# Two-layer mixer network followed by retention and dilated attention blocks

A Trainium2 kernel in raw Bass, and a series of changes to it. Each change is traced through the code, then its result is given.

The activations stay transposed in `hT`, and each projection is a chain of TensorE matmuls in which `product3` forms three products of operands split into high and low parts. Python code records steps on one `Engine` object per queue. Each signalled step returns a (semaphore, count) token that later steps name as a wait, and `barrier` makes the four compute engines wait for one another's last tokens. Weights stream over the sync queue into four raw slots, with three split slots for the tiles that are split, and eight PSUM banks rotate through `Banks` together with the tokens of their last readers. SBUF scratch sits at fixed offsets from `XN`, `MID` and `TEMPS`, and successive stages place their own buffers over the same bytes.

## The inputs

The reference program's inputs, by name, type and shape:

~~~text
x: float32 [1, 256, 1024]
c: float32 [1, 1024]
ctx: float32 [1, 256, 1024]
c_ctx: float32 [1024]
ada_w: float32 [2, 1024, 9216]
ada_b: float32 [2, 9216]
norm_ffn1: float32 [2, 1024]
norm_mix: float32 [2, 1024]
norm_ffn2: float32 [2, 1024]
ffn1_w_in: float32 [2, 1024, 5632]
ffn1_w_out: float32 [2, 2816, 1024]
ffn2_w_in: float32 [2, 1024, 5632]
ffn2_w_out: float32 [2, 2816, 1024]
mix_w_out: float32 [2, 1024, 1024]
even_w_in: float32 [1, 1024, 2592]
gla_gate_w: float32 [1, 2, 16, 384]
gla_gate_b: float32 [1, 2, 384]
gla_norm: float32 [1, 128]
odd_w_in: float32 [1, 1024, 3072]
conv_w: float32 [1, 3, 256]
conv_b: float32 [1, 256]
lambda_q1: float32 [1, 64]
lambda_k1: float32 [1, 64]
lambda_q2: float32 [1, 64]
lambda_k2: float32 [1, 64]
diff_norm: float32 [1, 128]
final_norm: float32 [1024]
ret_w_in_2: float32 [1, 1024, 6144]
ret_w_out_2: float32 [1, 2048, 1024]
attn_w_in_2: float32 [1, 1024, 9216]
attn_w_out_2: float32 [1, 1024, 1024]
rel_bias_2: float32 [48, 32]
ffn_w_up_2: float32 [2, 1024, 5632]
ffn_w_down_2: float32 [2, 2816, 1024]
ln_gain_2: float32 [2, 2, 1024]
ln_bias_2: float32 [2, 2, 1024]
~~~

## The kernel

This version passes the check below. Parts that the changes do not touch are left out, as marked.

~~~python
import math
from contextlib import ExitStack
import numpy as np
import concourse.bass as bass
from concourse import mybir
P = 128
F32 = mybir.dt.float32
F32R = mybir.dt.float32r
ALU = mybir.AluOpType
ACT = mybir.ActivationFunctionType
AX = mybir.AxisListType.X
D = 1024
KC = D // P
T = 256
TB = T // P
FFN = 2816
FC = FFN // P
HALVES = ((0, 12), (12, 10))
EPS_RMS = 1e-6
EPS_LN = 1e-5
MODS = 9
GLA_HEADS, GLA_DK, GLA_DV, GLA_CHUNK, GLA_TAU = 6, 64, 128, 64, 16.0
NCH = 2 * T // GLA_CHUNK
DIFF_HEADS, HD = 6, 64
LAM_INIT = 0.8 - 0.6 * math.exp(-0.3)
RET_HEADS, RET_DK, RET_DV = 4, 256, 512
ATT_HEADS, ATT_GROUPS = 16, 3
DILATED = ((128, 1), (512, 4), (2048, 16))
NUM_BUCKETS, MAX_DISTANCE = 32, 2048
ALPHA = 4 ** 0.25
NEG = -1e30
SMALL = [("cond", 2 * KC), ("ada_b", 2 * MODS * KC), ("norm_ffn1", 2 * KC), ("norm_mix", 2 * KC),
# ... lines 33 to 35 left out
SMALL_AT = {}
# ... lines 37 to 40 left out
SMALL_N = _at
XN, MID, TEMPS, WORK = 0, 32768, 90496, 106880
UNIT = 2048
NRAW, NSPLIT = 4, 3
class Engine:
    def __init__(self, sem):
        self.sem, self.count, self.steps, self.first = sem, 0, [], []
    def do(self, op, *after, signal=True):
        waits = [t for t in (*self.first, *after) if t is not None]
        self.first = []
        self.steps.append([waits, op, signal])
        if signal:
            self.count += 1
            return (self.sem, self.count)
        return None
    def last(self):
        if not self.steps:
            return None
        if not self.steps[-1][2]:
            self.steps[-1][2] = True
            self.count += 1
        return (self.sem, self.count)
# ... lines 63 to 76 left out
    def __init__(self, tiles):
        self.tiles, self.order, self.readers = tiles, list(range(len(tiles))), [()] * len(tiles)
    def take(self):
        b = self.order.pop(0)
        return b, self.tiles[b], self.readers[b]
    def free(self, b, *readers):
        self.readers[b] = readers
        self.order.append(b)
class Unit:
    pass
class Recorder:
    def __init__(self, hi, lo, raw):
        self.plan, self.tiles = [], (hi, lo, raw)
    def take(self, w, k0, kn, c0, cn, split=True):
        self.plan.append((w, k0, kn, c0, cn, split))
        u = Unit()
        u.hi, u.lo, u.raw = (t[:, 0, 0:kn * cn].rearrange("p (k c) -> p k c", k=kn) for t in self.tiles)
        u.ready = ()
        return u
    def done(self, unit, token):
        pass
class Weights:
    def __init__(self, plan, hi, lo, raw, sync, sems, act, dve, pool):
        self.plan, self.hi, self.lo, self.raw = plan, hi, lo, raw
        self.sync, self.sems, self.act, self.dve, self.pool = sync, sems, act, dve, pool
        self.loaded = self.split = self.taken = 0
        self.raw_free = [()] * NRAW
        self.split_free = [()] * NSPLIT
        self.split_slot = 0
        self.units = []
    def load_tile(self):
# ... lines 108 to 113 left out
        src = w[k0 * P:(k0 + kn) * P, c0:c0 + cn].rearrange("(k p) c -> p k c", p=P)
        self.sync.do(lambda e: e.dma_start(u.raw, src).then_inc(self.sems[slot], 16), *self.raw_free[slot], signal=False)
        u.loaded = (self.sems[slot], 16 * (i // NRAW + 1))
        u.ready = (u.loaded,)
# ... lines 118 to 151 left out
    def take(self, w, k0, kn, c0, cn, split=True):
        self.pump()
        u = self.units[self.taken]
        assert self.taken < self.split and self.plan[self.taken][1:] == (k0, kn, c0, cn, split)
        self.taken += 1
        return u
    def done(self, u, token):
        if u.is_split:
            self.split_free[u.split_slot] = (token,)
        else:
            self.raw_free[u.slot] = (token,)
        self.pump()
class Program:
    def __init__(self, nc, io, handles, engines, stream):
        self.nc, self.io, self.h = nc, io, handles
        self.pe, self.act_e, self.dve, self.pool, self.sync = engines
        self.w = stream
        self.banks = Banks(handles["psum"])
        self.ada_next = 0
        self.loads = 0
        self.mod_ready = {}
    def mm(self, out, lhsT, rhs, start, stop, *after, signal=False, loose=False):
        return self.pe.do(lambda e: e.matmul(out, lhsT, rhs, start=start, stop=stop,
                                             skip_group_check=loose), *after, signal=signal)
    def transpose(self, out, in_, *after, signal=False):
        ident = self.h["ident"]
        return self.pe.do(lambda e: e.transpose(out, in_, ident[:, :]), *after, signal=signal)
    def act(self, out, in_, func, *after, scale=1.0, bias=0.0, accum=None):
        if accum is None:
            return self.act_e.do(lambda e: e.activation(out, in_, func, bias=bias, scale=scale), *after)
        return self.act_e.do(lambda e: e.activation(out, in_, func, bias=bias, scale=scale,
                                                    accum_out=accum), *after)
    def tt(self, out, a, b, op, *after, eng=None):
        return (eng or self.dve).do(lambda e: e.tensor_tensor(out, a, b, op), *after)
    def ts(self, out, a, s1, s2, op0, op1, *after, eng=None):
        if s2 is None:
            return (eng or self.dve).do(lambda e: e.tensor_scalar(out, a, s1, None, op0), *after)
        return (eng or self.dve).do(lambda e: e.tensor_scalar(out, a, s1, s2, op0, op1), *after)
    def stt(self, out, a, s, b, op0, op1, *after):
        return self.dve.do(lambda e: e.scalar_tensor_tensor(out, a, s, b, op0, op1), *after)
    def scan(self, out, keep, a, *after):
        return self.dve.do(lambda e: e.tensor_tensor_scan(out, keep, a, 0.0, ALU.mult, ALU.add), *after)
    def recip(self, out, a, *after):
        return self.dve.do(lambda e: e.reciprocal(out, a), *after)
    def rmax(self, out, a, *after):
        return self.dve.do(lambda e: e.tensor_reduce(out, a, AX, ALU.max, negate=True), *after)
    def copy(self, out, a, *after):
        return self.dve.do(lambda e: e.tensor_copy(out, a), *after)
    def load(self, dst, src, *after):
        sem = self.h["load_sems"][self.loads]
        self.loads += 1
        self.sync.do(lambda e: e.dma_start(dst, src).then_inc(sem, 16), *after, signal=False)
        return (sem, 16)
    def place(self, name, at, shape, dtype=F32):
        key = (name, at)
        if key not in self.h["placed"]:
            self.h["placed"][key] = self.nc.alloc_sbuf_tensor_at(name, shape, dtype, offset=self.h["work"] + at)
        return self.h["placed"][key]
    def barrier(self):
        tokens = [e.last() for e in (self.pe, self.act_e, self.dve, self.pool)]
        for e in (self.pe, self.act_e, self.dve, self.pool):
            e.first = list(tokens)
        return tokens
    def small(self, name, a=0, b=None):
        s, e = SMALL_AT[name]
        return self.h["small"][:, s + a:(e if b is None else s + b)]
    def product3(self, out, a_hi, a_lo, b_hi, b_lo, start, stop, *after, signal=False):
        self.mm(out, a_hi, b_hi, start, False, *after)
        self.mm(out, a_hi, b_lo, False, False)
        return self.mm(out, a_lo, b_hi, False, stop, signal=signal)
    def project(self, u, c, x, n, bank, after, ks=range(KC), k0=0, start=True, stop=True, cols=0):
        ks = list(ks)
        for i, k in enumerate(ks):
            t = self.product3(bank[:, 0:n], u.hi[:, k - k0, c:c + P], u.lo[:, k - k0, c:c + P],
                              x.hi[:, k, cols:cols + n], x.lo[:, k, cols:cols + n],
                              start and i == 0, stop and i == len(ks) - 1,
                              *u.ready, *x.ready[k], *(after if i == 0 else ()), signal=i == len(ks) - 1)
        return t
    def project_first(self, units, x, n, **kw):
        jobs = [(u, c, *self.banks.take()) for u in units for c in (0, P)]
        for k in range(KC):
            out = []
            for u, c, b, bank, free in jobs:
                t = self.product3(bank[:, 0:n], u.hi[:, k, c:c + P], u.lo[:, k, c:c + P], x.hi[:, k, 0:n], x.lo[:, k, 0:n],
                                  k == 0, k == KC - 1, *u.ready, *x.ready[k], *free, signal=k == KC - 1)
                out.append((b, bank, t))
        return out
    def project_tiles(self, w, cols, x, n, between=lambda: None):
        for i in range(0, len(cols), 2):
            pair = cols[i:i + 2]
            if i == 0 and len(pair) == 2:
                us = [self.w.take(w, 0, KC, c, 256) for c in pair]
                done = self.project_first(us, x, n)
                for q, u in enumerate(us):
                    self.w.done(u, done[2 * q + 1][2])
                    yield done[2 * q:2 * q + 2]
                between()
            else:
                for c in pair:
                    u = self.w.take(w, 0, KC, c, 256)
                    done = []
                    for q in range(2):
                        b, bank, free = self.banks.take()
                        done.append((b, bank, self.project(u, q * P, x, n, bank, free)))
                    self.w.done(u, done[1][2])
                    yield done
                    between()
    def project_rows(self, u, cn, x, tb, bank, after):
        for k in range(KC):
            t = self.product3(bank[:, 0:cn], x.hi[:, k, tb * P:(tb + 1) * P], x.lo[:, k, tb * P:(tb + 1) * P],
                              u.hi[:, k, 0:cn], u.lo[:, k, 0:cn], k == 0, k == KC - 1,
                              *u.ready, *x.ready[k], *(after if k == 0 else ()), signal=k == KC - 1)
        return t
    def ada_step(self):
        if self.ada_next >= 2 * MODS * 4:
            self.ada_finish()
            return
        h = self.h
        i = self.ada_next
        self.ada_next += 1
        layer, c = divmod(i, MODS * 4)
        u = self.w.take(self.io["ada_w"][layer], 0, KC, c * 256, 256, split=False)
        b, bank, free = self.banks.take()
        for k in range(KC):
            g = k % 4
            t = self.mm(bank[32 * g:32 * g + 32, 0:256], h["cs"][:, k, :], u.raw[:, k, :], k < 4, k >= 4,
                        *u.ready, self.cs_ready, *free, signal=k >= 4)
        self.w.done(u, t)
        s = i % 2
        e = self.act(h["ada_rows"][:, s, :], bank[:, 0:256], ACT.Copy, t, *self.ada_free[s])
        self.banks.free(b, e)
        self.ada_finish()
        self.ada_open = (i, s, e, layer * MODS * KC + 2 * c)
    def ada_finish(self):
# ... lines 286 to 299 left out
        self.banks.free(b, e)
    def ada_until(self, layer, part):
        last = (layer * MODS + part + 1) * 4
        while self.ada_next < last:
            self.ada_step()
        if last - 1 not in self.mod_ready:
            self.ada_finish()
        return self.mod_ready[last - 1]
    def mod(self, layer, part):
        at = (layer * MODS + part) * KC
        return self.h["mod"][:, at:at + KC, :]
# ... lines 311 to 374 left out
    def split_into(self, hi, lo, src, *after, free=()):
        a = self.act(hi, src, ACT.Copy, *after, *free)
        b = self.tt(lo, src, hi.bitcast(F32), ALU.subtract, a, *after, *free)
        return [a, b]
    def ffn(self, w_in, w_out, x, n, update, between=lambda: None, before_down=lambda half: None):
# ... lines 380 to 384 left out
        def gated(q, b, bank, t):
            gates[q] = self.act(h["sg"][:, q, 0:n], bank[:, 0:n], ACT.Silu, t, *self.sg_free[q])
            self.banks.free(b, gates[q])
        for half, (j0, jn) in enumerate(HALVES):
            ready = []
            for j in range(j0, j0 + jn, 2):
# ... lines 391 to 405 left out
                for q in range(2):
                    if j == 0:
                        gated(q, *done[q])
                    b, bank, t = done[2 + q]
                    d = self.tt(h["tmp"][:, q, 0:n], bank[:, 0:n], h["sg"][:, q, 0:n], ALU.mult, t, gates[q],
                                *self.tmp_free[q])
                    self.banks.free(b, d)
# ... lines 413 to 424 left out
            for c in range(KC // 2):
                pair = [self.banks.take() for _ in range(2)]
                for part in range(2):
                    u = self.w.take(w_out, j0 + part * hk, hk, c * 256, 256)
                    ends = []
                    for q in range(2):
                        t = self.project(u, q * P, hid, n, pair[q][1], pair[q][2],
                                         ks=range(part * hk, part * hk + hk), k0=part * hk, start=part == 0, stop=part == 1)
                        ends.append(t)
                    self.w.done(u, t)
                for q in range(2):
                    d = update(2 * c + q, pair[q][1], ends[q], half)
                    self.banks.free(pair[q][0], d)
                between()
            hid_free = (t,)
    def gated_update(self, layer, part, factor, n, last_half=1):
        h = self.h
        hT = h["hT"]
        def gate():
            mt = self.ada_until(layer, part)
            self.gate_ready = self.ts(h["gate"][:, :, :], self.mod(layer, part), factor, None, ALU.mult, None, mt,
                                      *self.gate_free)
        def update(k, bank, ready, half):
            ends = []
            for c in range(n // T):
                cs = slice(c * T, (c + 1) * T)
                ends.append(self.stt(hT[:, k, cs], bank[:, cs], h["gate"][:, k, c:c + 1], hT[:, k, cs], ALU.mult, ALU.add,
                                     ready, self.gate_ready, *self.h_ready))
            self.gate_free = (ends[-1],)
            self.h_tok[k] = ends[-1]
            if half == last_half:
                self.square_sum(k, hT[:, k, 0:n], n, *ends)
            return ends[-1]
        return gate, update
    def mix_out(self, w_out, x, n, update, kn=KC):
# ... lines 460 to 478 left out
        self.x_free = (t,)
    def evac(self, dst, bank, t, eng="act", func=ACT.Copy, scale=1.0, *after):
        if eng == "act":
            return self.act(dst, bank, func, t, *after, scale=scale)
        return self.copy(dst, bank, t, *after)
    def even_mixer(self, x):
        h, io, n = self.h, self.io, 2 * T
        w = io["even_w_in"]
        q = self.place("gla_q", MID, [P, 3, n])
        k = self.place("gla_k", MID + 6144, [P, 3, n])
        v = self.place("gla_v", MID + 12288, [P, 4, 768])
        r = self.place("gla_r", MID + 24576, [P, 6, n])
        zf = self.place("gla_zf", MID + 36864, [P, 4, 256])
        zg = self.place("gla_zg", MID + 40960, [P, n])
        gw = self.place("gla_gw", MID + 43008, [P, 2, 384])
        fy = self.place("four_y", MID + 46080, [P, 2, n])
        bar = self.barrier()
        z = self.pool.do(lambda e: e.memset(gw[96:128, :, :], 0.0), *bar)
        gwt = [self.load(gw[96 + 16 * d:112 + 16 * d, d, :], io["gate_w"][d], z, *bar) for d in range(2)]
        qk = []
        for c, done in enumerate(self.project_tiles(w, [256, 512, 768], x, n, self.ada_step)):
            for j, (b, bank, t) in enumerate(done):
                m = 2 * c + j
                dst = q[:, m, :] if m < 3 else k[:, m - 3, :]
                e = self.act(dst, bank[:, :], ACT.Copy, t, scale=GLA_DK ** -0.5 if m < 3 else 1.0)
                self.banks.free(b, e)
                qk.append(e)
        u = self.w.take(w, 0, KC, 2592 - P, P)
        b, bank, free = self.banks.take()
        t = self.project(u, 0, x, n, bank, free)
        self.w.done(u, t)
        zgt = self.act(zg[96:128, :], bank[96:128, :], ACT.Copy, t)
        self.banks.free(b, zgt)
        def rows(c0, dst, c):
            u = self.w.take(w, 0, KC, c0, 256)
            ends = []
            for tb in range(4):
                b, bank, free = self.banks.take()
                t = self.project_rows(u, 256, x, tb, bank, free)
                e = self.copy(dst[:, tb, c:c + 256], bank[:, 0:256], t)
                self.banks.free(b, e)
                ends.append(e)
            self.w.done(u, t)
            self.ada_step()
            return ends
        zft = rows(0, zf, 0)
        vt = [e for c in range(3) for e in rows(1024 + 256 * c, v, 256 * c)]
        rt = []
        for c in range(3):
            u = self.w.take(w, 0, KC, 1792 + 256 * c, 256)
# ... lines 529 to 619 left out
        def decayed(m):
            for o in dirs:
                w_ = o.sets[m % 2]
                w_.qd_t = self.tt(w_.qd[:, :], w_.qd[:, :], q[:, m, :], ALU.mult, w_.e1, *qk)
                w_.kd_t = self.tt(w_.kd[:, :], w_.kd[:, :], k[:, m, :], ALU.mult, w_.e2, *qk, eng=self.pool)
                w_.ks_t = self.tt(w_.ks[:, :], w_.ks[:, :], k[:, m, :], ALU.mult, w_.e3, *qk)
# ... lines 626 to 717 left out
        for hd in range(6):
            b, bank, free = self.banks.take()
            taken.append((b, bank))
            outs += [(bank, tb * P, free) for tb in range(4)]
            if len(taken) == 6:
                break
        read, toks = self.columns_to_rows(sbank, t, 24, GLA_DV, EPS_RMS, outs)
        self.banks.free(sbank_b, read)
        for hd in range(6):
            y = self.stt(r[:, hd, :], r[:, hd, :], self.small("gla_norm"), taken[hd][1][:, :], ALU.mult, ALU.mult,
                         toks[4 * hd + 3])
            self.banks.free(taken[hd][0], y)
            self.x.ready.append(self.split_into(xh[:, 2 + hd, :], xl[:, 2 + hd, :], r[:, hd, :], y))
        return self.x
    def rope(self, dst, src, cos, sin, rot, n, *after):
        b, bank, free = self.banks.take()
        t = self.mm(bank[:, 0:n], rot, src, True, True, *after, *free, signal=True)
        s = self.rope_i % 2
        self.rope_i += 1
        h = self.h
        t1 = self.tt(h["rt"][:, s, 0:n], bank[:, 0:n], sin, ALU.mult, t, *self.rt_free[s])
        self.banks.free(b, t1)
        t2 = self.tt(dst, src, cos, ALU.mult, t, *after, eng=self.pool)
        t3 = self.tt(dst, dst, h["rt"][:, s, 0:n], ALU.add, t1, t2)
        self.rt_free[s] = (t3,)
        return t3
    def odd_mixer(self, x):
        h, io = self.h, self.io
        w = io["odd_w_in"]
        q = self.place("df_q", MID, [P, 6, T])
        k = self.place("df_k", MID + 6144, [P, 6, 2 * T])
        v = self.place("df_v", MID + 18432, [P, 4, 768])
        z3 = self.place("df_z", MID + 30720, [P, 3, 2, T])
        cs = self.place("df_cs", MID + 36864, [P, 2, T])
        rot = self.place("df_rot", MID + 38912, [P, P])
        raw = self.place("df_raw", MID + 39424, [P, 4, T])
        h["rt"] = self.place("df_rt", MID + 43520, [P, 2, T])
        self.rt_free = [(), ()]
        y = self.place("df_y", MID + 45568, [P, 8, T])
        bar = self.barrier()
        ccs = self.load(cs[:, :, :], io["axial"], *bar)
        crot = self.load(rot[:, :], io["axial_rot"], *bar)
        lam = self.small("lambdas")
        lv = h["lam"]
        t = self.tt(lv[0:64, 0:2], lam[0:64, 0:2], lam[0:64, 2:4], ALU.mult)
        b, bank, free = self.banks.take()
        t = self.mm(bank[:, 0:2], h["ones"][0:64, :], lv[0:64, 0:2], True, True, t, *free, signal=True)
        t = self.act(lv[:, 2:4], bank[:, 0:2], ACT.Exp, t)
        self.banks.free(b, t)
        t = self.tt(lv[:, 4:5], lv[:, 3:4], lv[:, 2:3], ALU.subtract, t)
        lam_t = self.ts(lv[:, 5:6], lv[:, 4:5], -LAM_INIT, None, ALU.add, None, t)
        zt = []
        for c, done in enumerate(self.project_tiles(w, [0, 256, 512], x, T, self.ada_step)):
            for j, (b, bank, t) in enumerate(done):
                e = self.act(z3[:, c, j, :], bank[:, 0:T], ACT.Copy, t)
                self.banks.free(b, e)
                zt.append(e)
        qt, kt = [], []
        raw_free = [()] * 4
        i = 0
        for part, dst, toks in ((0, q, qt), (1, k, kt)):
            for c in range(3):
                u = self.w.take(w, 0, KC, 768 + 768 * part + 256 * c, 256)
                for j in range(2):
                    m = 2 * c + j
                    n = T * (1 + part)
                    b, bank, free = self.banks.take()
                    t = self.project(u, j * P, x, n, bank, free)
                    s = i % 4
                    i += 1
                    e = self.act(raw[:, s, :], bank[:, 0:T], ACT.Copy, t, *raw_free[s])
                    if part:
                        e2 = self.act(k[:, m, T:2 * T], bank[:, T:2 * T], ACT.Copy, t)
                        toks.append(e2)
                        self.banks.free(b, e2)
                    else:
                        self.banks.free(b, e)
                    e = self.rope(dst[:, m, 0:T], raw[:, s, :], cs[:, 0, :], cs[:, 1, :], rot[:, :], T, e, ccs, crot)
                    raw_free[s] = (e,)
                    toks.append(e)
                self.w.done(u, t)
                self.ada_step()
        vt = []
        for c in range(3):
            u = self.w.take(w, 0, KC, 2304 + 256 * c, 256)
            for tb in range(4):
                b, bank, free = self.banks.take()
                t = self.project_rows(u, 256, x, tb, bank, free)
                e = self.copy(v[:, tb, 256 * c:256 * c + 256], bank[:, 0:256], t)
                self.banks.free(b, e)
                vt.append(e)
            self.w.done(u, t)
            self.ada_step()
        conv_y = []
        for j in range(2):
            u_ = z3[:, 1, j, :]
            tap = [self.small("conv_w", 2 * a + j, 2 * a + j + 1) for a in range(3)]
            t = self.tt(u_, z3[:, 1, j, :], z3[:, 2, j, :], ALU.mult, *zt)
            t = self.ts(y[:, j, :], u_, tap[1], self.small("conv_b", j, j + 1), ALU.mult, ALU.add, t)
            t = self.stt(y[:, j, 1:T], u_[:, 0:T - 1], tap[0], y[:, j, 1:T], ALU.mult, ALU.add, t)
            t = self.stt(y[:, j, 0:T - 1], u_[:, 1:T], tap[2], y[:, j, 0:T - 1], ALU.mult, ALU.add, t)
            conv_y.append(self.tt(y[:, j, :], y[:, j, :], z3[:, 0, j, :], ALU.mult, t, *zt))
        bar = self.barrier()
        NS = 3
        e_ = self.place("df_e", XN, [P, NS, 2, 2 * T])
        aT = self.place("df_aT", XN + 12288, [P, NS, 4, P])
# ... lines 824 to 831 left out
        def scores(i):
            hd, qb = jobs[i]
            st[i] = []
            for s in range(2):
                b, bank, free = self.banks.take()
                t = self.mm(bank[:, :], q[64 * s:64 * s + 64, hd, qb * P:(qb + 1) * P], k[64 * s:64 * s + 64, hd, :],
                            True, True, *qt, *kt, *free, signal=True)
                c = sc[:, i, :]
                m = self.rmax(c[:, s:s + 1], bank[:, :], t)
# ... lines 841 to 845 left out
        def combine(i):
            c = sc[:, i, :]
            a, e1 = e_[:, i % NS, 0, :], e_[:, i % NS, 1, :]
            t = self.recip(c[:, 6:8], c[:, 4:6], *st[i])
            t1 = self.tt(c[:, 7:8], c[:, 7:8], h["lam"][:, 5:6], ALU.mult, t, lam_t)
            t2 = self.ts(a, a, c[:, 6:7], None, ALU.mult, None, t, *st[i])
            t3 = self.stt(a, e1, c[:, 7:8], a, ALU.mult, ALU.add, t1, t2)
            st[i] = t3
        def turn(i):
            b, bank, free = self.banks.take()
            for kb in range(4):
                t = self.transpose(bank[:, kb * P:(kb + 1) * P], e_[:, i % NS, 0, kb * P:(kb + 1) * P], st[i], *free,
                                   signal=kb == 3)
            e_free[i % NS] = (t,)
            e = self.act(aT[:, i % NS, :, :], bank[:, :].rearrange("p (a b) -> p a b", a=4), ACT.Copy, t, *aT_free[i % NS])
            self.banks.free(b, e)
            st[i] = e
# ... lines 863 to 907 left out
        return self.x
    def residual_update(self, first):
        hT = self.h["hT"]
        def update(k, bank, ready, half):
# ... lines 912 to 924 left out
    def layer_norm(self, which, split=True):
# ... lines 926 to 939 left out
        for k in range(KC):
            g = self.small("ln_gain", which * KC + k, which * KC + k + 1)
            bb = self.small("ln_bias", which * KC + k, which * KC + k + 1)
            s = k % 2
            t = self.stt(h["tmp"][:, s, 0:T], hT[:, k, 0:T], g, rows[:, 0:T], ALU.mult, ALU.mult, rt, d[k], *self.tmp_free[s])
            o = self.ts(hT[:, k, 0:T], h["tmp"][:, s, 0:T], bb, None, ALU.add, None, t, eng=self.pool)
            ready_h.append(o)
            if split:
                e = self.act(x.hi[:, k, 0:T], h["tmp"][:, s, 0:T], ACT.Identity, t, *self.x_free, bias=bb)
                f = self.stt(x.lo[:, k, 0:T], h["tmp"][:, s, 0:T], bb, x.hi[:, k, 0:T].bitcast(F32), ALU.add, ALU.subtract,
                             e, t, *self.x_free)
                self.tmp_free[s] = (o, e, f)
                x.ready.append([e, f])
            else:
                self.tmp_free[s] = (o,)
        self.banks.free(rb, t)
        self.h_ready = tuple(ready_h)
        return x
    def retention(self, x):
        h, io = self.h, self.io
        w = io["ret_w_in"]
        q = self.place("rt_q", MID, [P, 8, T])
        k = self.place("rt_k", MID + 8192, [P, 8, T])
        v = self.place("rt_v", MID + 16384, [P, TB, 2048])
        gate = self.place("rt_g", MID + 32768, [P, 16, T])
        cs = self.place("rt_cs", MID + 49152, [P, 2, 2, T])
        raw = self.place("rt_raw", MID + 53248, [P, 2, T])
        rot = self.place("rt_rot", MID + 55296, [P, P])
        h["rt"] = self.place("rt_rt", MID + 55808, [P, 2, T])
        self.rt_free = [(), ()]
        bar = self.barrier()
        ccs = self.load(cs[:, :, :, :], io["ret_rope"], *bar)
        crot = self.load(rot[:, :], io["pair_rot"], *bar)
        qk = []
        raw_free = [(), ()]
        for c, done in enumerate(self.project_tiles(w, [256 * c for c in range(8)], x, T)):
            for j, (b, bank, t) in enumerate(done):
                m = 2 * c + j
                e = self.act(raw[:, j, :], bank[:, 0:T], ACT.Copy, t, *raw_free[j])
                self.banks.free(b, e)
                dst = q[:, m, :] if m < 8 else k[:, m - 8, :]
                e = self.rope(dst, raw[:, j, :], cs[:, 0, m % 2, :], cs[:, 1, m % 2, :], rot[:, :], T, e, ccs, crot)
                raw_free[j] = (e,)
                qk.append(e)
        vt = []
        for c in range(8):
            u = self.w.take(w, 0, KC, 2048 + 256 * c, 256)
            for tb in range(TB):
                b, bank, free = self.banks.take()
                t = self.project_rows(u, 256, x, tb, bank, free)
                e = self.copy(v[:, tb, 256 * c:256 * c + 256], bank[:, 0:256], t)
                self.banks.free(b, e)
                vt.append(e)
            self.w.done(u, t)
        gt = []
        for c in range(8):
            u = self.w.take(w, 0, KC, 4096 + 256 * c, 256)
            for j in range(2):
                b, bank, free = self.banks.take()
                t = self.project(u, j * P, x, T, bank, free)
                e = self.act(gate[:, 2 * c + j, :], bank[:, 0:T], ACT.Silu, t)
                self.banks.free(b, e)
                gt.append(e)
            self.w.done(u, t)
        bar = self.barrier()
        dec = self.place("rt_dec", XN, [P, 4, 384])
        S = self.place("rt_S", XN + 6144, [P, 2, 384])
        yb = self.place("rt_y", XN + 9216, [P, 2, 4, T])
        sqr = self.place("rt_sq", XN + 17408, [P, 4, T])
        cdec = self.load(dec[:, :, :], io["decay"], *bar)
        s_free = [(), ()]
        y_free = [(), ()]
        sq_free = ()
        for hd in range(RET_HEADS):
            s = hd % 2
            b, bank, free = self.banks.take()
            for jb, (i0, i1, at) in enumerate(((0, T, 0), (P, T, T))):
                for c in range(2):
                    t = self.mm(bank[:, at:at + i1 - i0], k[:, 2 * hd + c, jb * P:(jb + 1) * P], q[:, 2 * hd + c, i0:i1],
                                c == 0, c == 1, *qk, *free, signal=c == 1)
            st = self.tt(S[:, s, :], bank[:, 0:384], dec[:, hd, :], ALU.mult, t, cdec, *s_free[s])
            self.banks.free(b, st)
            ys = []
# ... lines 1023 to 1032 left out
            for c in range(4):
                t = self.mm(mbank[:, 0:T], h["ones"][:, :], yb[:, s, c, :], c == 0, c == 3, ys[c], *mfree, signal=c == 3)
            mu = self.act(h["tmp"][:, 0, 0:T], mbank[:, 0:T], ACT.Copy, t, *self.tmp_free[0], scale=1.0 / RET_DV)
            self.banks.free(mb, mu)
            sb_, sbank, sfree = self.banks.take()
            ds = []
            for c in range(4):
                d = self.tt(yb[:, s, c, :], yb[:, s, c, :], h["tmp"][:, 0, 0:T], ALU.subtract, mu, ys[c], t)
                e = self.act(sqr[:, c, :], yb[:, s, c, :], ACT.Square, d, *sq_free)
                ds.append((d, e))
            self.tmp_free[0] = (d,)
            for tb in range(TB):
                for c in range(4):
                    t = self.mm(sbank[:, tb:tb + 1], sqr[:, c, tb * P:(tb + 1) * P], h["ones"][:, 0:1], c == 0, c == 3,
                                ds[c][1], *sfree, signal=c == 3)
            sq_free = (t,)
            rb, rows, rfree = self.banks.take()
            read, toks = self.columns_to_rows(sbank, t, TB, RET_DV, EPS_LN, [(rows, tb * P, rfree) for tb in range(TB)])
            self.banks.free(sb_, read)
            for c in range(4):
                y = self.tt(yb[:, s, c, :], yb[:, s, c, :], rows[:, 0:T], ALU.mult, toks[-1], ds[c][0], ds[c][1])
                f = self.tt(gate[:, hd * 4 + c, :], gate[:, hd * 4 + c, :], yb[:, s, c, :], ALU.mult, y, *gt, eng=self.pool)
            y_free[s] = (f,)
            self.banks.free(rb, y)
        bar = self.barrier()
        r = Unit()
        r.hi = self.place("rt_hi", MID, [P, 16, T], F32R)
        r.lo = self.place("rt_lo", MID + 16384, [P, 16, T], F32R)
        r.ready = [self.split_into(r.hi[:, c, :], r.lo[:, c, :], gate[:, c, :]) for c in range(16)]
        return r
    def dilated(self, x):
        h, io = self.h, self.io
        w = io["attn_w_in"]
        NQ = ATT_GROUPS * 8
        q = self.place("at_q", MID, [P, NQ, T])
        k = self.place("at_k", MID + 24576, [P, NQ, T])
        v = self.place("at_v", MID + 49152, [P, TB, 3072])
        bar = self.barrier()
        qt = []
        for part, dst in ((0, q), (1, k)):
            for c, done in enumerate(self.project_tiles(w, [3072 * part + 256 * c for c in range(12)], x, T)):
                for j, (b, bank, t) in enumerate(done):
                    e = self.act(dst[:, 2 * c + j, :], bank[:, 0:T], ACT.Copy, t)
                    self.banks.free(b, e)
                    qt.append(e)
        vt = []
        for c in range(12):
            u = self.w.take(w, 0, KC, 6144 + 256 * c, 256)
            for tb in range(TB):
                b, bank, free = self.banks.take()
                t = self.project_rows(u, 256, x, tb, bank, free)
                e = self.copy(v[:, tb, 256 * c:256 * c + 256], bank[:, 0:256], t)
                self.banks.free(b, e)
                vt.append(e)
            self.w.done(u, t)
        bar = self.barrier()
        NB = 2
        bias = self.place("at_bias", XN, [P, NB, 3, T])
        e_ = self.place("at_e", XN + 6144, [P, 2, 3 * T + 3 * P])
        pT = self.place("at_pT", XN + 15360, [P, 9, P])
        o = self.place("at_o", XN + 19968, [P, TB, D])
        sc = self.place("at_sc", XN + 28160, [P, 16, 8])
        wide = self.place("at_wide", XN + 28672, [16, 2, 384])
        oh = self.place("at_onehot", XN, [32, 3, 384])
        mk = self.place("at_mask", XN + 6144, [16, 3, 384])
        coh = self.load(oh[:, :, :], io["onehot"], *bar)
        cmk = self.load(mk[:, :, :], io["dist_mask"], *bar)
        rel = self.small("rel_bias")
        toks = []
        stored = []
        for g in range(3):
            b, bank, free = self.banks.take()
            t = self.mm(bank[0:16, 0:384], rel[0:32, 16 * g:16 * g + 16], oh[:, g, :], True, True, coh, *free, signal=True)
            t = self.tt(wide[:, g % 2, :], bank[0:16, 0:384], mk[:, g, :], ALU.add, t, cmk, *(stored[g - 2:g - 1] if g >= 2 else ()))
            self.banks.free(b, t)
            stored.append(self.load(io["bias_rows"][g], wide[:, g % 2, :], t))
        nbar = self.barrier()
        bias_t = {}
        bias_free = [list(nbar)] * NB
        def fetch(hd):
            s = hd % NB
            src = self.io["bias_windows"](hd)
            bias_t[hd] = self.load(bias[:, s, :, :], src, *stored, *bias_free[s])
# ... lines 1116 to 1121 left out
        def scores(hd):
# ... lines 1123 to 1131 left out
            E = e_[:, s, :]
# ... lines 1133 to 1185 left out
        for i in range(ATT_HEADS + 1):
            if i < ATT_HEADS:
                scores(i)
            if i >= 1:
                turn(i - 1)
                values(i - 1)
        bar = self.barrier()
        r = Unit()
        r.hi = self.place("at_hi", MID, [P, 8, T], F32R)
# ... lines 1195 to 1197 left out
        for c in range(KC):
            b, bank, free = self.banks.take()
            for tb in range(TB):
                t = self.transpose(bank[:, tb * P:(tb + 1) * P], o[:, tb, c * P:(c + 1) * P], *free, signal=tb == 1)
            e = self.copy(oT[:, c, :], bank[:, 0:T], t)
            self.banks.free(b, e)
            r.ready.append(self.split_into(r.hi[:, c, :], r.lo[:, c, :], oT[:, c, :], e))
        return r
    def run(self, stop=99):
        h, io = self.h, self.io
        hT = h["hT"]
        self.acc_free = self.coef_free = self.gate_free = self.rs_free = self.x_free = ()
        self.sq_free = [(), ()]
        self.sq2_free = [(), ()]
        self.tmp_free = [(), ()]
        self.sg_free = [(), ()]
        self.diag_free = [(), (), (), ()]
        self.ada_free = [(), ()]
        self.ada_open = None
        self.h_tok = [None] * KC
        self.rope_i = 0
        self.x = Unit()
        self.x.hi = self.place("x_hi", XN, [P, KC, 2 * T], F32R)
        self.x.lo = self.place("x_lo", XN + 16384, [P, KC, 2 * T], F32R)
        self.small_ready = self.load(h["small"][:, :], io["small"])
        hl = self.load(hT[:, :, :], io["hT"])
        ci = self.load(h["ident"][:, :], io["ident"])
        o1 = self.pool.do(lambda e: e.memset(h["ones"][:, :], 1.0))
        o2 = self.pool.do(lambda e: e.memset(h["mean"][:, :], 1.0 / D))
        o3 = self.pool.do(lambda e: e.memset(h["eps"][:, 0:1], EPS_RMS))
        o4 = self.pool.do(lambda e: e.memset(h["eps"][:, 1:2], EPS_LN))
        o5 = self.pool.do(lambda e: e.memset(h["one"][:, :], 1.0))
        z = self.pool.do(lambda e: e.memset(h["cs"][:, :, :], 0.0))
        self.fold_ready = self.load(h["fold"][:, :], io["fold"])
        self.cs_ready = self.act(h["cs"][:, :, 0:2], self.small("cond").rearrange("p (k c) -> p k c", c=2), ACT.Silu,
                                 self.small_ready, z)
        self.h_ready = (hl,)
        for e in (self.pe, self.act_e, self.dve):
            e.first = [o5, ci, self.small_ready]
        for k in range(KC):
            self.square_sum(k, hT[:, k, :], 2 * T, hl)
        def layer(l, n2):
            x = self.prenorm(hT, 2 * T, l, "norm_ffn1", 0, self.h_ready, self.sum_tok)
            gate, upd = self.gated_update(l, 2, 0.5, 2 * T)
            self.ffn(io["ffn1_w_in"][l], io["ffn1_w_out"][l], x, 2 * T, upd, between=self.ada_step,
                     before_down=lambda half: gate() if half == 0 else None)
            self.h_ready = tuple(self.h_tok)
            if stop <= 10 * l + 1:
                return True
            x = self.prenorm(hT, 2 * T, l, "norm_mix", 3, self.h_ready, self.sum_tok)
            x = (self.even_mixer if l == 0 else self.odd_mixer)(x)
            gate, upd = self.gated_update(l, 5, 1.0, n2)
# ... lines 1250 to 1286 left out
    def finish(self):
        t = [e.last() for e in (self.pe, self.act_e, self.dve, self.pool)]
        sem = self.h["out_sem"]
        hT, out = self.h["hT"], self.io["out"]
        self.sync.do(lambda e: e.dma_start(out, hT[:, :, 0:T]).then_inc(sem, 16), *t, signal=False)
        self.sync.do(lambda e: e.wait_ge(sem, 16), signal=False)
def build(nc, io, stop=99):
    with ExitStack() as ctx:
        def sb(name, shape, dt=F32):
            return ctx.enter_context(nc.sbuf_tensor(name, shape, dt))
        def sem(name):
            return ctx.enter_context(nc.semaphore(name))
# ... lines 1299 to 1311 left out
        h["psum"] = [ctx.enter_context(nc.psum_tensor(f"bank{i}", [P, 512], F32)) for i in range(8)]
        h["load_sems"] = [sem(f"s_load{i}") for i in range(48)]
        h["out_sem"] = sem("s_out")
        at = TEMPS
        def place(name, at, shape):
            return nc.alloc_sbuf_tensor_at(name, shape, F32, offset=h["work"] + at)
        h["acc"] = place("acc", at, [P, 2 * T])
# ... lines 1319 to 1325 left out
        def engines():
            return [Engine(sems[n]) for n in ("pe", "act", "dve", "pool")] + [Engine(None)]
# ... lines 1328 to 1336 left out
        def _(e):
            eng[4].emit(e)
        @block.tensor
        def _(e):
            eng[0].emit(e)
        @block.scalar
        def _(e):
            eng[1].emit(e)
        @block.vector
        def _(e):
            eng[2].emit(e)
        @block.gpsimd
        def _(e):
            eng[3].emit(e)
def shape_constants():
    f = np.float32
    out = {"ident": np.eye(P, dtype=f)}
    out["fold"] = np.tile(np.eye(32, 2), (4, 1))
# ... lines 1355 to 1414 left out
def chunks(v):
    return v.reshape(-1, P).T
def tall(v):
    return np.concatenate([v, np.zeros((P - v.shape[0], v.shape[1]), v.dtype)], 0)
WEIGHTS = ["ada_w", "ffn1_w_in", "ffn1_w_out", "ffn2_w_in", "ffn2_w_out", "mix_w_out"]
PLAIN = {"even_w_in": "even_w_in", "odd_w_in": "odd_w_in", "ret_w_in": "ret_w_in_2", "ret_w_out": "ret_w_out_2",
         "attn_w_in": "attn_w_in_2", "attn_w_out": "attn_w_out_2"}
PAIRS = {"ffn_w_up": "ffn_w_up_2", "ffn_w_down": "ffn_w_down_2"}
def kernel(stop=99, **inp):
# ... lines 1424 to 1447 left out
    io = {n: nc.dram_tensor("in_" + n, v.shape, F32, kind="ExternalInput").ap() for n, v in arrays.items()}
    out = nc.dram_tensor("out_T", [P, KC, T], F32, kind="ExternalOutput")
    io["out"] = out.ap()
    rows = nc.dram_tensor("bias_rows", [ATT_GROUPS, ATT_HEADS, 384], F32, kind="Internal")
# ... lines 1452 to 1458 left out
~~~

## The check

Each version is built for the chip and then run in the instruction-level simulator with its race detector on. The run must end, and the outputs must be finite and agree with the reference within bounds. A version can fail by a data race (a PSUM bank conflict among them), a semaphore race, a deadlock, NaN or inf, wrong values, a read of memory that it has not written, or a refusal by the build. The simulator fills memory that was never written with NaN and refuses most reads of bytes that still belong to an earlier tile.

## Change 1, to the kernel above

~~~diff
--- before.py
+++ after.py
@@ -437,6 +437,7 @@
                     self.banks.free(pair[q][0], d)
                 between()
             hid_free = (t,)
+        self.mid_free = (t,)
     def gated_update(self, layer, part, factor, n, last_half=1):
         h = self.h
         hT = h["hT"]
@@ -492,8 +493,9 @@
         zg = self.place("gla_zg", MID + 40960, [P, n])
         gw = self.place("gla_gw", MID + 43008, [P, 2, 384])
         fy = self.place("four_y", MID + 46080, [P, 2, n])
-        bar = self.barrier()
-        z = self.pool.do(lambda e: e.memset(gw[96:128, :, :], 0.0), *bar)
+        bar = self.mid_free
+        z = self.pool.do(lambda e: e.memset(gw[96:128, :, :], 0.0), *bar, self.pool.last())
+        self.pool.first = [z]
         gwt = [self.load(gw[96 + 16 * d:112 + 16 * d, d, :], io["gate_w"][d], z, *bar) for d in range(2)]
         qk = []
         for c, done in enumerate(self.project_tiles(w, [256, 512, 768], x, n, self.ada_step)):
@@ -741,6 +743,13 @@
         t3 = self.tt(dst, dst, h["rt"][:, s, 0:n], ALU.add, t1, t2)
         self.rt_free[s] = (t3,)
         return t3
+    def rope_later(self, done, *args):
+        self.rope_open.append((done, args))
+        self.rope_flush(2)
+    def rope_flush(self, keep=0):
+        while len(self.rope_open) > keep:
+            done, args = self.rope_open.pop(0)
+            done(self.rope(*args))
     def odd_mixer(self, x):
         h, io = self.h, self.io
         w = io["odd_w_in"]
~~~

In `even_mixer` the barrier gives way to `mid_free`, the token of `ffn`'s last matmul, the `gw` memset also waits for `self.pool.last()` and becomes the Pool queue's next wait, and unused rope helpers are added. Two things are to be checked: whether `mid_free` covers every earlier access to the bytes that the `gla_` buffers reuse, and whether the `gw` memset is ordered against all neighbouring Pool work.

`gla_q` starts at `MID`, and `fy` ends at `MID` + 46,080 + 4,096 = `MID` + 50,176. `x_lo` ends exactly at `MID`, and `TEMPS` is `MID` + 57,728, so the reused bytes lie in the region between them, which holds the hidden chunks of `ffn` (placed in lines left out). TensorE reads those in `self.project(u, q * P, hid, n, ...)`, waiting `*x.ready[k]` for each chunk. `ffn` itself releases them with `hid_free = (t,)`, and `mid_free` holds the same `t`. The Trainium skill's TensorE page has matmuls complete in program order, so that token closes every read and the writes behind it. The memset and the `gw` loads wait on `bar`; the printed copies into the other `gla_` buffers wait on later matmuls.

`self.pool.last()` is evaluated before `do` appends the memset, so it names the preceding Pool step. Pool steps each add one, so that count needs all of them complete. Afterwards `self.pool.first = [z]` puts `z` into the next Pool step's waits, and later steps queue behind it. No printed line outside the rope helpers calls them. Both places hold.

Verdict: it passes the check.

Result: the version passed the check.

## Change 2, on top of change 1

~~~diff
--- before.py
+++ after.py
@@ -744,11 +744,12 @@
         self.rt_free[s] = (t3,)
         return t3
     def rope_later(self, done, *args):
-        self.rope_open.append((done, args))
-        self.rope_flush(2)
-    def rope_flush(self, keep=0):
-        while len(self.rope_open) > keep:
-            done, args = self.rope_open.pop(0)
+        self.rope_flush()
+        self.rope_open = (done, args)
+    def rope_flush(self):
+        if self.rope_open is not None:
+            done, args = self.rope_open
+            self.rope_open = None
             done(self.rope(*args))
     def odd_mixer(self, x):
         h, io = self.h, self.io
@@ -763,18 +764,9 @@
         h["rt"] = self.place("df_rt", MID + 43520, [P, 2, T])
         self.rt_free = [(), ()]
         y = self.place("df_y", MID + 45568, [P, 8, T])
-        bar = self.barrier()
+        bar = self.mid_free
         ccs = self.load(cs[:, :, :], io["axial"], *bar)
         crot = self.load(rot[:, :], io["axial_rot"], *bar)
-        lam = self.small("lambdas")
-        lv = h["lam"]
-        t = self.tt(lv[0:64, 0:2], lam[0:64, 0:2], lam[0:64, 2:4], ALU.mult)
-        b, bank, free = self.banks.take()
-        t = self.mm(bank[:, 0:2], h["ones"][0:64, :], lv[0:64, 0:2], True, True, t, *free, signal=True)
-        t = self.act(lv[:, 2:4], bank[:, 0:2], ACT.Exp, t)
-        self.banks.free(b, t)
-        t = self.tt(lv[:, 4:5], lv[:, 3:4], lv[:, 2:3], ALU.subtract, t)
-        lam_t = self.ts(lv[:, 5:6], lv[:, 4:5], -LAM_INIT, None, ALU.add, None, t)
         zt = []
         for c, done in enumerate(self.project_tiles(w, [0, 256, 512], x, T, self.ada_step)):
             for j, (b, bank, t) in enumerate(done):
@@ -801,9 +793,11 @@
                         self.banks.free(b, e2)
                     else:
                         self.banks.free(b, e)
-                    e = self.rope(dst[:, m, 0:T], raw[:, s, :], cs[:, 0, :], cs[:, 1, :], rot[:, :], T, e, ccs, crot)
-                    raw_free[s] = (e,)
-                    toks.append(e)
+                    def turned(t, s=s, toks=toks):
+                        raw_free[s] = (t,)
+                        toks.append(t)
+                    self.rope_later(turned, dst[:, m, 0:T], raw[:, s, :], cs[:, 0, :], cs[:, 1, :], rot[:, :], T, e, ccs,
+                                    crot)
                 self.w.done(u, t)
                 self.ada_step()
         vt = []
@@ -816,7 +810,17 @@
                 self.banks.free(b, e)
                 vt.append(e)
             self.w.done(u, t)
+            self.rope_flush()
             self.ada_step()
+        lam = self.small("lambdas")
+        lv = h["lam"]
+        t = self.tt(lv[0:64, 0:2], lam[0:64, 0:2], lam[0:64, 2:4], ALU.mult)
+        b, bank, free = self.banks.take()
+        t = self.mm(bank[:, 0:2], h["ones"][0:64, :], lv[0:64, 0:2], True, True, t, *free, signal=True)
+        t = self.act(lv[:, 2:4], bank[:, 0:2], ACT.Exp, t)
+        self.banks.free(b, t)
+        t = self.tt(lv[:, 4:5], lv[:, 3:4], lv[:, 2:3], ALU.subtract, t)
+        lam_t = self.ts(lv[:, 5:6], lv[:, 4:5], -LAM_INIT, None, ALU.add, None, t)
         conv_y = []
         for j in range(2):
             u_ = z3[:, 1, j, :]
@@ -972,24 +976,26 @@
         v = self.place("rt_v", MID + 16384, [P, TB, 2048])
         gate = self.place("rt_g", MID + 32768, [P, 16, T])
         cs = self.place("rt_cs", MID + 49152, [P, 2, 2, T])
-        raw = self.place("rt_raw", MID + 53248, [P, 2, T])
-        rot = self.place("rt_rot", MID + 55296, [P, P])
-        h["rt"] = self.place("rt_rt", MID + 55808, [P, 2, T])
+        rot = self.place("rt_rot", MID + 53248, [P, P])
+        h["rt"] = self.place("rt_rt", MID + 53760, [P, 2, T])
+        raw = self.place("rt_raw", TEMPS + 2048, [P, 4, T])
         self.rt_free = [(), ()]
-        bar = self.barrier()
+        bar = self.mid_free
         ccs = self.load(cs[:, :, :, :], io["ret_rope"], *bar)
         crot = self.load(rot[:, :], io["pair_rot"], *bar)
         qk = []
-        raw_free = [(), ()]
+        raw_free = [()] * 4
         for c, done in enumerate(self.project_tiles(w, [256 * c for c in range(8)], x, T)):
             for j, (b, bank, t) in enumerate(done):
                 m = 2 * c + j
-                e = self.act(raw[:, j, :], bank[:, 0:T], ACT.Copy, t, *raw_free[j])
+                e = self.act(raw[:, m % 4, :], bank[:, 0:T], ACT.Copy, t, *raw_free[m % 4])
                 self.banks.free(b, e)
                 dst = q[:, m, :] if m < 8 else k[:, m - 8, :]
-                e = self.rope(dst, raw[:, j, :], cs[:, 0, m % 2, :], cs[:, 1, m % 2, :], rot[:, :], T, e, ccs, crot)
-                raw_free[j] = (e,)
-                qk.append(e)
+                def turned(t, s=m % 4):
+                    raw_free[s] = (t,)
+                    qk.append(t)
+                self.rope_later(turned, dst, raw[:, m % 4, :], cs[:, 0, m % 2, :], cs[:, 1, m % 2, :], rot[:, :], T, e, ccs,
+                                crot)
         vt = []
         for c in range(8):
             u = self.w.take(w, 0, KC, 2048 + 256 * c, 256)
@@ -1000,6 +1006,7 @@
                 self.banks.free(b, e)
                 vt.append(e)
             self.w.done(u, t)
+            self.rope_flush()
         gt = []
         for c in range(8):
             u = self.w.take(w, 0, KC, 4096 + 256 * c, 256)
@@ -1076,7 +1083,6 @@
         q = self.place("at_q", MID, [P, NQ, T])
         k = self.place("at_k", MID + 24576, [P, NQ, T])
         v = self.place("at_v", MID + 49152, [P, TB, 3072])
-        bar = self.barrier()
         qt = []
         for part, dst in ((0, q), (1, k)):
             for c, done in enumerate(self.project_tiles(w, [3072 * part + 256 * c for c in range(12)], x, T)):
@@ -1225,6 +1231,7 @@
         self.ada_open = None
         self.h_tok = [None] * KC
         self.rope_i = 0
+        self.rope_open = None
         self.x = Unit()
         self.x.hi = self.place("x_hi", XN, [P, KC, 2 * T], F32R)
         self.x.lo = self.place("x_lo", XN + 16384, [P, KC, 2 * T], F32R)
~~~

The change defers each `rope` by one step, moves the lambda block later, moves `rt_raw` to `TEMPS + 2048`, and replaces or drops the opening barriers of `odd_mixer`, `retention` and `dilated`. Two things are to be checked: whether `rt_raw`'s first writes follow every earlier access to those bytes, and whether `dilated`'s copies into `at_v` follow every earlier access to the bytes it shares with the `TEMPS` buffers.

`rt_raw` takes 4 × 256 × 4 = 4,096 bytes from `TEMPS + 2048`. Its first writes are ACT copies waiting on `t`, the k = 7 matmul of `project_first`, issued after TensorE waited `*x.ready[k]` for all eight k. Slots return through `raw_free`, set one step later and needed four steps later. The break lies at the other place.

`at_v` runs from 81,920 for 24,576 bytes, so it covers the first 16,000 bytes from `TEMPS` (90,496), where `acc` is placed and, in lines left out, the other temporaries, `tmp` among them. In `layer_norm` each `tmp` slot has three readers: `o` on Pool, `e` on ACT and `f` on DVE. `x.ready.append([e, f])` leaves `o` out. The step for k waits `*self.tmp_free[s]`, so k = 7 brings DVE only to `o` of k = 5.

`dilated` now opens without a barrier. `self.copy(v[:, tb, 256 * c:256 * c + 256], bank[:, 0:256], t)` waits only for TensorE, which waited for the weight tile and `[e, f]`. Nothing printed orders it after `o` of k = 6, so DVE may overwrite `tmp` slot 0 while Pool still reads it: a data race.

Verdict: it fails with a data race.

Result: the version failed with a data race.

~~~text
RaceCondition: Single-core race (core 0)
WRITE(at_v_123) without proper synchronization with prior op READ(tmp_51) which is Pool instruction #156, but this WRITE is only synchronized with Pool instructions through #155.
Prior Instruction I-26641 :  PL TensorScalarPtr wait:S[s_dve]>=1458 out=[dt.float32@hT_set+3072:[[4096, 128], [1, 256]]] in=[dt.float32@tmp_51_set:[[1024, 128], [1, 256]], dt.float32@small_set+282:[[348, 128], [1, 1]]] op0=AluOpType.add reverse0=False op1=AluOpType.bypass reverse1=False apply_transpose=False is_tensor_scalar_addr=False is_scalar_tensor_tensor=False is_tensor_tensor_scan=False negate_second_output=False  update:S[s_pool]++1
[cut]
~~~

## Change 3, on top of change 1

This one passes the check and is taken as given; later changes start from it.

~~~diff
--- before.py
+++ after.py
@@ -744,11 +744,12 @@
         self.rt_free[s] = (t3,)
         return t3
     def rope_later(self, done, *args):
-        self.rope_open.append((done, args))
-        self.rope_flush(2)
-    def rope_flush(self, keep=0):
-        while len(self.rope_open) > keep:
-            done, args = self.rope_open.pop(0)
+        self.rope_flush()
+        self.rope_open = (done, args)
+    def rope_flush(self):
+        if self.rope_open is not None:
+            done, args = self.rope_open
+            self.rope_open = None
             done(self.rope(*args))
     def odd_mixer(self, x):
         h, io = self.h, self.io
@@ -763,18 +764,9 @@
         h["rt"] = self.place("df_rt", MID + 43520, [P, 2, T])
         self.rt_free = [(), ()]
         y = self.place("df_y", MID + 45568, [P, 8, T])
-        bar = self.barrier()
+        bar = self.mid_free
         ccs = self.load(cs[:, :, :], io["axial"], *bar)
         crot = self.load(rot[:, :], io["axial_rot"], *bar)
-        lam = self.small("lambdas")
-        lv = h["lam"]
-        t = self.tt(lv[0:64, 0:2], lam[0:64, 0:2], lam[0:64, 2:4], ALU.mult)
-        b, bank, free = self.banks.take()
-        t = self.mm(bank[:, 0:2], h["ones"][0:64, :], lv[0:64, 0:2], True, True, t, *free, signal=True)
-        t = self.act(lv[:, 2:4], bank[:, 0:2], ACT.Exp, t)
-        self.banks.free(b, t)
-        t = self.tt(lv[:, 4:5], lv[:, 3:4], lv[:, 2:3], ALU.subtract, t)
-        lam_t = self.ts(lv[:, 5:6], lv[:, 4:5], -LAM_INIT, None, ALU.add, None, t)
         zt = []
         for c, done in enumerate(self.project_tiles(w, [0, 256, 512], x, T, self.ada_step)):
             for j, (b, bank, t) in enumerate(done):
@@ -801,9 +793,11 @@
                         self.banks.free(b, e2)
                     else:
                         self.banks.free(b, e)
-                    e = self.rope(dst[:, m, 0:T], raw[:, s, :], cs[:, 0, :], cs[:, 1, :], rot[:, :], T, e, ccs, crot)
-                    raw_free[s] = (e,)
-                    toks.append(e)
+                    def turned(t, s=s, toks=toks):
+                        raw_free[s] = (t,)
+                        toks.append(t)
+                    self.rope_later(turned, dst[:, m, 0:T], raw[:, s, :], cs[:, 0, :], cs[:, 1, :], rot[:, :], T, e, ccs,
+                                    crot)
                 self.w.done(u, t)
                 self.ada_step()
         vt = []
@@ -816,7 +810,17 @@
                 self.banks.free(b, e)
                 vt.append(e)
             self.w.done(u, t)
+            self.rope_flush()
             self.ada_step()
+        lam = self.small("lambdas")
+        lv = h["lam"]
+        t = self.tt(lv[0:64, 0:2], lam[0:64, 0:2], lam[0:64, 2:4], ALU.mult)
+        b, bank, free = self.banks.take()
+        t = self.mm(bank[:, 0:2], h["ones"][0:64, :], lv[0:64, 0:2], True, True, t, *free, signal=True)
+        t = self.act(lv[:, 2:4], bank[:, 0:2], ACT.Exp, t)
+        self.banks.free(b, t)
+        t = self.tt(lv[:, 4:5], lv[:, 3:4], lv[:, 2:3], ALU.subtract, t)
+        lam_t = self.ts(lv[:, 5:6], lv[:, 4:5], -LAM_INIT, None, ALU.add, None, t)
         conv_y = []
         for j in range(2):
             u_ = z3[:, 1, j, :]
@@ -972,24 +976,26 @@
         v = self.place("rt_v", MID + 16384, [P, TB, 2048])
         gate = self.place("rt_g", MID + 32768, [P, 16, T])
         cs = self.place("rt_cs", MID + 49152, [P, 2, 2, T])
-        raw = self.place("rt_raw", MID + 53248, [P, 2, T])
-        rot = self.place("rt_rot", MID + 55296, [P, P])
-        h["rt"] = self.place("rt_rt", MID + 55808, [P, 2, T])
+        rot = self.place("rt_rot", MID + 53248, [P, P])
+        h["rt"] = self.place("rt_rt", MID + 53760, [P, 2, T])
+        raw = self.place("rt_raw", TEMPS + 2048, [P, 4, T])
         self.rt_free = [(), ()]
-        bar = self.barrier()
+        bar = self.mid_free
         ccs = self.load(cs[:, :, :, :], io["ret_rope"], *bar)
         crot = self.load(rot[:, :], io["pair_rot"], *bar)
         qk = []
-        raw_free = [(), ()]
+        raw_free = [()] * 4
         for c, done in enumerate(self.project_tiles(w, [256 * c for c in range(8)], x, T)):
             for j, (b, bank, t) in enumerate(done):
                 m = 2 * c + j
-                e = self.act(raw[:, j, :], bank[:, 0:T], ACT.Copy, t, *raw_free[j])
+                e = self.act(raw[:, m % 4, :], bank[:, 0:T], ACT.Copy, t, *raw_free[m % 4])
                 self.banks.free(b, e)
                 dst = q[:, m, :] if m < 8 else k[:, m - 8, :]
-                e = self.rope(dst, raw[:, j, :], cs[:, 0, m % 2, :], cs[:, 1, m % 2, :], rot[:, :], T, e, ccs, crot)
-                raw_free[j] = (e,)
-                qk.append(e)
+                def turned(t, s=m % 4):
+                    raw_free[s] = (t,)
+                    qk.append(t)
+                self.rope_later(turned, dst, raw[:, m % 4, :], cs[:, 0, m % 2, :], cs[:, 1, m % 2, :], rot[:, :], T, e, ccs,
+                                crot)
         vt = []
         for c in range(8):
             u = self.w.take(w, 0, KC, 2048 + 256 * c, 256)
@@ -1000,6 +1006,7 @@
                 self.banks.free(b, e)
                 vt.append(e)
             self.w.done(u, t)
+            self.rope_flush()
         gt = []
         for c in range(8):
             u = self.w.take(w, 0, KC, 4096 + 256 * c, 256)
@@ -1076,7 +1083,6 @@
         q = self.place("at_q", MID, [P, NQ, T])
         k = self.place("at_k", MID + 24576, [P, NQ, T])
         v = self.place("at_v", MID + 49152, [P, TB, 3072])
-        bar = self.barrier()
         qt = []
         for part, dst in ((0, q), (1, k)):
             for c, done in enumerate(self.project_tiles(w, [3072 * part + 256 * c for c in range(12)], x, T)):
@@ -1090,7 +1096,7 @@
             for tb in range(TB):
                 b, bank, free = self.banks.take()
                 t = self.project_rows(u, 256, x, tb, bank, free)
-                e = self.copy(v[:, tb, 256 * c:256 * c + 256], bank[:, 0:256], t)
+                e = self.copy(v[:, tb, 256 * c:256 * c + 256], bank[:, 0:256], t, *self.h_ready)
                 self.banks.free(b, e)
                 vt.append(e)
             self.w.done(u, t)
@@ -1225,6 +1231,7 @@
         self.ada_open = None
         self.h_tok = [None] * KC
         self.rope_i = 0
+        self.rope_open = None
         self.x = Unit()
         self.x.hi = self.place("x_hi", XN, [P, KC, 2 * T], F32R)
         self.x.lo = self.place("x_lo", XN + 16384, [P, KC, 2 * T], F32R)
~~~

## Change 4, on top of change 3

~~~diff
--- before.py
+++ after.py
@@ -1076,6 +1076,22 @@
         r.lo = self.place("rt_lo", MID + 16384, [P, 16, T], F32R)
         r.ready = [self.split_into(r.hi[:, c, :], r.lo[:, c, :], gate[:, c, :]) for c in range(16)]
         return r
+    def bias_rows(self, at, *after):
+        io = self.io
+        oh = self.place("at_onehot", at, [32, 3, 384])
+        mk = self.place("at_mask", at + 4608, [16, 3, 384])
+        wide = self.place("at_wide", at + 9216, [16, 3, 384])
+        coh = self.load(oh[:, :, :], io["onehot"], *after, *self.h_ready)
+        cmk = self.load(mk[:, :, :], io["dist_mask"], *after, *self.h_ready)
+        rel = self.small("rel_bias")
+        stored = []
+        for g in range(3):
+            b, bank, free = self.banks.take()
+            t = self.mm(bank[0:16, 0:384], rel[0:32, 16 * g:16 * g + 16], oh[:, g, :], True, True, coh, *free, signal=True)
+            t = self.tt(wide[:, g, :], bank[0:16, 0:384], mk[:, g, :], ALU.add, t, cmk)
+            self.banks.free(b, t)
+            stored.append(self.load(io["bias_rows"][g], wide[:, g, :], t))
+        return stored
     def dilated(self, x):
         h, io = self.h, self.io
         w = io["attn_w_in"]
@@ -1090,6 +1106,8 @@
                     e = self.act(dst[:, 2 * c + j, :], bank[:, 0:T], ACT.Copy, t)
                     self.banks.free(b, e)
                     qt.append(e)
+            if part == 0:
+                stored = self.bias_rows(MID + 49152, *qt)
         vt = []
         for c in range(12):
             u = self.w.take(w, 0, KC, 6144 + 256 * c, 256)
~~~

The change adds `bias_rows`, which `dilated` calls after the `q` projections with scratch at `MID + 49152`, while the existing bias computation stays in place. Two things are to be checked: whether the second set of stores into `io["bias_rows"]` is ordered after the first, and whether the copies into `at_v` are ordered after every read of the `at_onehot`, `at_mask` and `at_wide` scratch beneath it.

`stored = []` in `dilated` discards the first stores' tokens, so the order must come from other waits. The second `coh` is issued behind those stores on the sync queue and fills 32 partitions, which the Trainium skill's DMA page spreads over all 16 engines. That page also makes each engine's semaphore increment land only after every earlier write of that engine. The second matmul waits for `coh`, its `tt` for the matmul, and the second store for the `tt`. The first stores have therefore landed.

The scratch spans 13,824 bytes from `MID + 49152`, all beneath `at_v`. Each store waits for its `tt`, which waited for `cmk` and for the matmul reading `at_onehot`, so once all three stores have landed, no use of the three buffers remains.

Four raw and three split slots let weight loads run at most seven units ahead, and twelve `k` units separate the stores from the first `v` unit. That unit's 128-partition load is queued behind the stores and uses 16 engines. `project_rows` needs it complete, and the copies wait on `t`. Both orders hold.

Verdict: it passes the check.

Result: the version passed the check.
